# A change to a kernel

A Trainium2 kernel in Tile. Each change is traced through the code before it is run; then its result is given, and at the end why.

## The inputs

From the reference program:

~~~python
D_MODEL = 1024
BATCH = 1
SEQ = 256
DEPTH = 2
GRID_W = 64
CTX_LEN = 256
HEAD_DIM = 64
ROPE_THETA = 10000.0
A_HEADS = 8
A_KV_HEADS = 2
Q_BLOCK = 128
NA_HEADS = 8
NA_WIN_R = 8
NA_WIN_C = 16
ML_HEADS = 4
ML_HEAD_DIM = 128
ML_CHUNK = 64
N_BRANCH = 3
BRANCH_W = 512
N_GROUPS = 4
EXPERTS_PER_GROUP = 8
N_EXPERTS = N_GROUPS * EXPERTS_PER_GROUP
TOP_K = 2
D_EXPERT = 256
EPS = 1e-6
NEG_INF = -1e30
IN_SPLITS = (
    A_HEADS * HEAD_DIM, A_KV_HEADS * HEAD_DIM, A_KV_HEADS * HEAD_DIM,
    NA_HEADS * HEAD_DIM, NA_HEADS * HEAD_DIM, NA_HEADS * HEAD_DIM,
    ML_HEADS * ML_HEAD_DIM, ML_HEADS * ML_HEAD_DIM, ML_HEADS * ML_HEAD_DIM, ML_HEADS * ML_HEAD_DIM,
    2 * 2 * ML_HEADS,
    N_BRANCH * D_MODEL,
)
IN_WIDTH = sum(IN_SPLITS)
kernel_name = 'hybrid_gqa_natten_mlstm_hmoe_dit'
_drawn_inputs = setup_inputs
def setup_inputs(seed: int = 0) -> dict:
    key = jax.random.key(seed)
    ks = jax.random.split(key, 24)
    f32 = jnp.float32
    nrm = lambda k, shape, s: jax.random.normal(k, shape, f32) * s
    b_ml_i = nrm(ks[11], (DEPTH, 2, ML_HEADS), 0.1)
    b_ml_f = 3.0 + 3.0 * jax.random.uniform(ks[12], (DEPTH, 2, ML_HEADS), f32)
    return {
        'x': nrm(ks[0], (BATCH, SEQ, D_MODEL), 1.0),
        'c': nrm(ks[1], (BATCH, D_MODEL), 1.0),
        'ctx': nrm(ks[2], (BATCH, CTX_LEN, D_MODEL), 1.0),
        'c_ctx': nrm(ks[3], (D_MODEL,), 1.0),
        'w_mod': nrm(ks[4], (DEPTH, D_MODEL, 6 * D_MODEL), 0.5 * D_MODEL ** -0.5),
        'b_mod': nrm(ks[5], (DEPTH, 6 * D_MODEL), 0.02),
        'g_norm': 1.0 + nrm(ks[6], (DEPTH, 2, D_MODEL), 0.02),
        'w_in': nrm(ks[7], (DEPTH, D_MODEL, IN_WIDTH), D_MODEL ** -0.5),
        'b_merge': nrm(ks[8], (DEPTH, N_BRANCH, D_MODEL), 0.02),
        'g_qk': 1.0 + nrm(ks[9], (DEPTH, 4, HEAD_DIM), 0.02),
        'rpb': nrm(ks[10], (DEPTH, NA_HEADS, 2 * NA_WIN_R - 1, 2 * NA_WIN_C - 1), 0.1),
        'b_mlstm': jnp.stack([b_ml_i, b_ml_f], axis=2),
        'g_ml': 1.0 + nrm(ks[13], (DEPTH, ML_HEADS * ML_HEAD_DIM), 0.02),
        'w_branch': nrm(ks[14], (DEPTH, N_BRANCH, BRANCH_W, D_MODEL), BRANCH_W ** -0.5),
        'w_out': nrm(ks[15], (DEPTH, D_MODEL, D_MODEL), D_MODEL ** -0.5),
        'w_group': nrm(ks[16], (DEPTH, D_MODEL, N_GROUPS), D_MODEL ** -0.5),
        'b_group': nrm(ks[17], (DEPTH, N_GROUPS), 0.01),
        'w_router': nrm(ks[18], (DEPTH, D_MODEL, N_EXPERTS), D_MODEL ** -0.5),
        'b_router': nrm(ks[19], (DEPTH, N_EXPERTS), 0.01),
        'w_gate_up': nrm(ks[20], (DEPTH, N_EXPERTS, D_MODEL, 2 * D_EXPERT), D_MODEL ** -0.5),
        'w_down': nrm(ks[21], (DEPTH, N_EXPERTS, D_EXPERT, D_MODEL), D_EXPERT ** -0.5),
    }
def setup_inputs(seed=0):
    import zlib
    import numpy as np
    out = dict(_drawn_inputs(seed))
    spreads = {}
    factors = {'g_norm': 3.071,
     'b_merge': 8.0,
     'g_qk': 8.0,
     'rpb': 8.0,
     'g_ml': 8.0,
     'b_group': 8.0,
     'b_router': 7.69}
    for name, (base, spread) in spreads.items():
        noise = np.random.default_rng([zlib.crc32(name.encode()), seed]).standard_normal(out[name].shape)
        drawn = base * np.exp(spread * noise) if base else spread * noise
        out[name] = jnp.asarray(drawn.astype(out[name].dtype))
    for name, factor in factors.items():
        out[name] = (out[name] * factor).astype(out[name].dtype)
    return out
~~~

## The kernel

This version passes the check below. Parts that the changes do not touch are left out, as marked.

~~~python
from contextlib import ExitStack
import numpy as np
import concourse.bass as bass
import concourse.tile as tile
from concourse import mybir
from concourse._compat import with_exitstack
from concourse.masks import make_identity
F32 = mybir.dt.float32
F32R = mybir.dt.float32r
BF16 = mybir.dt.bfloat16
I32 = mybir.dt.int32
AF = mybir.ActivationFunctionType
ALU = mybir.AluOpType
AX = mybir.AxisListType
PSUM = bass.MemoryType.PSUM
DEPTH = 2
D = 1024
LAT = 256
CTX = 256
N = LAT + CTX
KT = D // 128
# ... lines 22 to 25 left out
CAP = 32
PTB = 3
A_ORDER = (0, 4, 1, 5, 2, 6, 3, 7)
class Slabs:
    def __init__(self, tiles, per):
        self.tiles, self.per = tiles, per
    def __getitem__(self, k):
        return self.tiles[k // self.per][:, k % self.per]
@with_exitstack
def tile_backbone(ctx: ExitStack, tc: tile.TileContext, T, out):
    nc = tc.nc
    const = ctx.enter_context(tc.tile_pool(name="const", bufs=1))
    slab = ctx.enter_context(tc.tile_pool(name="slab", bufs=1))
    wp = ctx.enter_context(tc.tile_pool(name="wp", bufs=1))
    tp = ctx.enter_context(tc.tile_pool(name="tp", bufs=1))
    ps = ctx.enter_context(tc.tile_pool(name="ps", bufs=1, space=PSUM))
    cnt = [0]
    def nm(p):
        cnt[0] += 1
        return f"{p}_{cnt[0]}"
    SB = {"h": 4, "mg": 2, "qkv": 6, "y": 3}
    def s8(tag, shape, dtype=F32):
        n = int(np.prod(shape))
        assert n <= 2048
        t = slab.tile([128, 2048], dtype, tag=tag, name=nm(tag), bufs=SB[tag])
        v = t[:, :n]
        if len(shape) == 2:
            v = v.rearrange("p (a b) -> p a b", b=shape[1])
        elif len(shape) == 3:
            v = v.rearrange("p (a b c) -> p a b c", b=shape[1], c=shape[2])
        return v
    def t2(shape, dtype=F32, tag="t2", bufs=4):
        return tp.tile([128] + list(shape), dtype, tag=tag, name=nm(tag), bufs=bufs)
    def bank(tag, bufs):
        return ps.tile([128, 512], F32, tag=tag, name=nm(tag), bufs=bufs)
    def pmm():
        return bank("mm", 4)
    def pat():
        return bank("at", 2)
    def ptr():
        return bank("tr", 1)
    def transposed(dst, src, use=None):
        dst, src = (x if isinstance(x, list) else [x] for x in (dst, src))
# ... lines 69 to 80 left out
    def a2(shape, dtype=F32):
        return t2(shape, dtype, tag="a2", bufs=4)
    stream = ["p"]
    def small(shape, dtype=F32, tag=None, bufs=1):
        n = int(np.prod(shape))
        w = max(n, 8)
        if tag is None:
            if n <= 8:
                tag, bufs, w = "s1" + stream[0], (12 if stream[0] == "p" else 2), 8
            else:
                tag, bufs, w = "sm" + stream[0], (7 if stream[0] == "p" else 4), 32
        t = tp.tile([128, w], dtype, tag=tag, name=nm(tag), bufs=bufs)
        v = t[:, :n]
        if len(shape) == 2:
            v = v.rearrange("p (a b) -> p a b", b=shape[1])
        elif len(shape) == 3:
            v = v.rearrange("p (a b c) -> p a b c", b=shape[1], c=shape[2])
        return v
# ... lines 99 to 103 left out
    ident = cst("ident", [128])
# ... lines 105 to 107 left out
    def load(name, shape, src, eng=None):
# ... lines 109 to 114 left out
    X = [None]
    def load_x(src, tag, nt, eng=nc.scalar):
        X[0] = slabs(tag, nt)
# ... lines 118 to 133 left out
    before = cst("before", [8, 8])
# ... lines 135 to 137 left out
    iota32 = load("iota32", [32], T["iota32"])
# ... lines 139 to 153 left out
    th = small([KT, 2])
    nc.scalar.activation(th, cT, AF.Tanh, bias=0.0, scale=0.5)
    c2 = small([KT, 2])
    nc.vector.scalar_tensor_tensor(c2, th, 1.0, cT, op0=ALU.add, op1=ALU.mult)
    nc.vector.tensor_scalar(cpad[:, 0:16].rearrange("p (k v) -> p k v", v=2), c2, 0.5, None, op0=ALU.mult)
    WB = 3
    def wraw(src, shape):
        t = wp.tile([128, 2048], F32, tag="wraw", name=nm("wraw"), bufs=WB)
        v = t[:, :shape[0] * shape[1]].rearrange("p (a b) -> p a b", b=shape[1])
        nc.sync.dma_start(v, src)
        return v
    def wsplit(w, shape):
        his, los = [], []
        pieces = []
        for t in (w if isinstance(w, list) else [w]):
            n = t.shape[1]
            hk = max(m for m in (4, 2, 1) if m * shape[1] <= 1024 and n % m == 0)
            pieces += [t[:, i:i + hk] for i in range(0, n, hk)]
        for src in pieces:
            hi = wp.tile([128, 1024], F32R, tag="whi", name=nm("whi"), bufs=3)
            lo = wp.tile([128, 1024], F32R, tag="wlo", name=nm("wlo"), bufs=3)
# ... lines 175 to 182 left out
    modT = [cst(f"modT{l}", [48, 2]) for l in range(DEPTH)]
    def mod_chunk(l, m, acc=pmm, w=None):
        if w is None:
            w = wraw(T["wmod"][l, m], [KT, 256])
        p = acc()
        for kk in range(2):
            for j in range(4):
                k = 2 * j + kk
                nc.tensor.matmul(
                    p[32 * j:32 * j + 32, :256], lhsT=cpad[:, 2 * k:2 * k + 32], rhs=w[:, k], start=(kk == 0), stop=(kk == 1))
        sb = t2([512])[:, :256]
        nc.scalar.copy(sb, p[:, :256])
        for i in range(2):
            nc.tensor.transpose(p[:, 256 + 128 * i:384 + 128 * i], sb[:, 128 * i:128 * i + 128], ident)
        dst = modT[l][:, 2 * m:2 * m + 2]
        view = p[:, 256:512].rearrange("p (t j v) -> p t v j", t=2, j=4)[:, :, 0:2]
        nc.vector.tensor_reduce(dst, view, axis=AX.X, op=ALU.add)
        nc.vector.tensor_tensor(
            out=dst, in0=dst, in1=bmod[:, l, 2 * m:2 * m + 2].unsqueeze(2).to_broadcast([128, 2, 2]), op=ALU.add)
    first = (0, 4, 1, 5, 2, 6, 3, 7)
    mods = [(0, m) for m in range(8, 24)] + [(1, m) for m in first] + [(1, m) for m in range(8, 24)]
    def mod_fill(n, acc=pmm, stop=0):
        for _ in range(n):
            if len(mods) > stop:
                mod_chunk(*mods.pop(0), acc)
    class Stats:
        def __init__(self, nt, split=True):
            self.nt, self.n, self.split, self.last = nt, 0, split, None
            self.acc = t2([512], tag="acc", bufs=1)
        def step(self, xk, pool=True):
            nt, acc = self.nt, self.acc
            if self.n == 0:
                nc.scalar.activation(acc[:, :nt], xk[:, :nt], AF.Square)
            else:
                sq = a2([512])
                nc.scalar.activation(sq[:, :nt], xk[:, :nt], AF.Square)
                if self.split and self.n == KT - 1:
                    self.last = sq
                else:
                    (nc.gpsimd if pool and self.n % 2 and self.n < KT - 1 else nc.vector).tensor_tensor(
                        out=acc[:, :nt], in0=acc[:, :nt], in1=sq[:, :nt], op=ALU.add)
            self.n += 1
# ... lines 225 to 247 left out
    def norm_scale(l, which, ks):
        part = 0 if which == 0 else 3
# ... lines 250 to 256 left out
    def modulate(l, which, k, A, dst, xk, r, nt):
        part = 0 if which == 0 else 3
        xn = a2([512])
        (nc.gpsimd if k % 2 else nc.vector).tensor_tensor(out=xn[:, :nt], in0=xk[:, :nt], in1=r[:, :nt], op=ALU.mult)
        for v_ in range(nt // 256):
# ... lines 262 to 278 left out
        return Slabs([s8(tag, [per, nq], dtype) for _ in range(KT // per)], per)
# ... lines 280 to 284 left out
    def mixers(l, need_ctx, xsrc, stats):
# ... lines 286 to 288 left out
        def scaled(ks, A=None):
# ... lines 290 to 296 left out
        def shifted(ks, A=None):
            A = norm_scale(l, 0, slice(ks[0], ks[-1] + 1)) if A is None else A
            for k in ks:
                hk = t2([512])
# ... lines 301 to 328 left out
        if l == 0:
# ... lines 330 to 342 left out
                nc.sync.dma_start(x.tiles[i // 2][:, 2 * (i % 2):2 * (i % 2) + 2], T["xT"][:, 2 * i:2 * i + 2])
            wm = {4: mod_w(4, "h")}
            w0 = wraw(win[12], [KT, 256])
# ... lines 346 to 357 left out
            pre_w = [split(w0, Slabs([s8("qkv", [KT, 256], F32R)], KT), Slabs([
                tp.tile([128, 4, 256], F32R, tag="PT", name=nm("wl"), bufs=PTB) for _ in range(2)], 4))]
# ... lines 360 to 399 left out
        def proj_t(src, ntt, wid=256):
# ... lines 401 to 417 left out
        def proj_f(src, nt, use, hh=hh, hl=hl):
# ... lines 419 to 461 left out
        def to_T(parts, H, dst, gain, lat_gain):
            for p in range(H // 2):
                q = pmm()
                for t in range(2 * len(parts)):
                    src = parts[t // 2][:, t % 2, 2 * p:2 * p + 2, :].rearrange("p h d -> p (h d)")
# ... lines 467 to 487 left out
        def attention(qT, kTv, vof, bias, yh, yl):
            def part(p, o, lat):
                k0, nkt = (0, 4) if lat else (2, 2)
                q0, nk = 128 * k0, 128 * nkt
                for qt in range(2):
                    PT = tp.tile([128, 2, 4, 128], F32, tag="PT", name=nm("PT"), bufs=PTB)
# ... lines 494 to 510 left out
                    for hf in range(2):
                        nc.vector.tensor_reduce(nmx[:, hf:hf + 1], S[hf], axis=AX.X, op=ALU.max, negate=True)
                    for hf in range(2):
                        nc.scalar.activation(
                            P[hf], S[hf], AF.Exp, bias=nmx[:, hf:hf + 1], scale=1.0, accum_out=sm[:, hf:hf + 1])
                    rs = small([2], tag="ars", bufs=3)
                    nc.vector.reciprocal(rs, sm)
                    for hf in range(2):
                        nc.vector.tensor_scalar(P[hf], P[hf], rs[:, hf:hf + 1], None, op0=ALU.mult)
                        if lat:
                            transposed(PT[:, hf], P[hf])
                    if not lat:
                        transposed([PT[:, 0, :nkt], PT[:, :, :nkt]], P)
                    for kt in range(nkt):
                        for hf in range(2):
                            nc.tensor.matmul(
                                o[64 * hf:64 * hf + 64, q], lhsT=vof(k0 + kt, p, hf), rhs=PT[:, hf, kt],
                                start=(kt == 0), stop=(kt == nkt - 1))
            for p in range(4):
                o = pao()
                part(p, o, True)
                if need_ctx:
                    part(p, o, False)
                split_psum(yh[:, p, :nq], yl[:, p, :nq], o[:, :nq])
        merged = []
        def gate(br, f, dst, p):
            nc.scalar.activation(dst, p, AF.Tanh, bias=hbm[:, l, br, f:f + 1], scale=0.5)
        def gates(br):
            G = slabs("qkv", nq)
# ... lines 540 to 542 left out
        def merge(br, yh, yl, G=None):
            for c in range(4):
                wb = wsplit(wraw(T["wbr"][l, br, c], [4, 256]), [4, 256])
                def branch(i, g):
                    f = 2 * c + i
                    bp = pmm()
                    cc = slice(128 * i, 128 * i + 128)
                    for k in range(4):
                        mm3(bp[:, :nq], wb[0][k][:, cc], wb[1][k][:, cc], yh[:, k, :nq], yl[:, k, :nq], k == 0, k == 3)
                    if br == 2:
                        if f == 0:
                            merged.append(slabs("mg", nq))
# ... lines 555 to 561 left out
                def use(i, p):
                    g = t2([512])
                    gate(br, 2 * c + i, g[:, :nq], p)
                    branch(i, g)
                if G is None:
                    proj_f(win[16 + 4 * br + c], nq, use)
                else:
                    for i in range(2):
                        branch(i, G[2 * c + i])
        kTM = s8("qkv", [4, N])
        qTM = s8("qkv", [4, N])
        shares = []
        def use_k(f, p, early):
            if not early:
                nc.scalar.activation(kTM[:, f], p, AF.Copy, scale=128 ** -0.5)
# ... lines 577 to 585 stand in the diff
            proj_f(win[10 + c], nq, lambda i, p: nc.scalar.copy(qTM[:, 2 * c + i, :nq], p))
        for f in shares:
            for v_ in range(2):
                c = slice(256 * v_, 256 * v_ + 256)
                nc.vector.tensor_scalar(kTM[:, f, c], kTM[:, f, c], shb[:, f, v_:v_ + 1], None, op0=ALU.add)
        vM = s8("qkv", [4, 512])
        banks, views = proj_t(T["winp"][l], 4, 272)
        pre = small([4, 16], tag="pre", bufs=1)
        for t in range(4):
            nc.vector.tensor_copy(vM[:, t, 0:256], views[t][:, 0:256])
            nc.vector.tensor_tensor(out=pre[:, t], in0=views[t][:, 256:272], in1=bml[:, l], op=ALU.add)
        banks, views = proj_t(win[9], 4)
        for b in range(2):
            nc.vector.tensor_copy(vM[:, 2 * b:2 * b + 2, 256:512], banks[b].rearrange("p (t c) -> p t c", t=2))
# ... lines 600 to 607 left out
        nc.scalar.activation(ab, ab, AF.Exp, bias=0.0, scale=-1.0)
        nc.scalar.activation(ab, ab, AF.Ln, bias=1.0, scale=1.0)
        nc.vector.tensor_scalar(lfv, fpre, 0.0, None, op0=ALU.min)
        nc.vector.tensor_sub(lf, lf, ab)
        parts = tp.tile([128, 4, 2, 3, 4], BF16, tag="lfp", name=nm("lfp"), bufs=1)
# ... lines 613 to 620 left out
        bc = pat()
        bcv = bc[:, :96].rearrange("p (t d i h) -> p t d i h", t=4, d=2, i=3)
        order = {0: [2, 3, 0, 1], 1: [3, 2, 1, 0]}
        for d in range(2):
            od = order[d]
            for n_, t in enumerate(od):
# ... lines 627 to 633 left out
        nc.vector.tensor_reduce(
            Bcv, bcv.rearrange("p t d i h -> p t d h i"), axis=AX.X, op=ALU.add)
# ... lines 636 to 638 left out
        yt = s8("mg", [4, N])
# ... lines 640 to 642 left out
        def gate_rows(h):
            nG[h] = tp.tile([128, 2, 512], F32, tag="PT", name=nm("nG"), bufs=PTB)
            for d in range(2):
                gp = pao()
                for t in range(4):
                    nc.tensor.matmul(
                        gp[:, 128 * t:128 * t + 128], lhsT=Gv[:, t, d, h:h + 1].to_broadcast([128, 128]),
                        rhs=ident, start=True, stop=True)
                nc.scalar.activation(nG[h][:, d], gp, AF.Copy, scale=-1.0)
# ... lines 652 to 655 left out
        def scan_tiles(h, lat):
# ... lines 657 to 694 left out
            for j in range(2):
# ... lines 696 to 698 left out
                PT = a2([512])
# ... lines 700 to 758 left out
        for c in range(2):
            banks, views = proj_t(win[7 + c], ntq)
            qk_chunk(banks, 4, slice(0, 256), 2, True, lambda p, c=c: qTB[:, 2 * c + p], False)
        flush()
        yhA, ylA = s8pair("qkv", nq)
        stream[0] = "a"
        attention(
            qTA, lambda p: kTA, lambda kt, p, hf: vA[:, kt, 64 * hf:64 * hf + 64], None, yhA, ylA)
        stream[0] = "p"
        yhM, ylM = s8pair("y", nq)
        def use_o(h, p):
            o = t2([512])
            nc.scalar.activation(o[:, :nq], p, AF.Tanh, bias=0.0, scale=0.5)
# ... lines 772 to 778 left out
        biases = [t2([8, 64], tag=tag, bufs=n) for tag, n in (("ropet", 1), ("kva", 2), ("kva", 2))]
        bi = [0]
        def bias(p, qt):
# ... lines 782 to 784 left out
            nc.gpsimd.tensor_tensor(out=b, in0=b, in1=cmask.unsqueeze(1).to_broadcast([128, 8, 64]), op=ALU.add)
            return b.rearrange("p (h j) c -> p h (j c)", h=2)
        yh, yl = s8pair("y", nq)
        attention(
            qTB, lambda p: kTB[:, p], lambda kt, p, hf: vB[:, kt, 128 * p + 64 * hf:128 * p + 64 * hf + 64],
            bias, yh, yl)
        stream[0] = "p"
        merge(0, yhA, ylA)
        w0 = []
        if not need_ctx:
            for c, tag in enumerate(['y', 'qkv']):
                w0.append(s8(tag, [KT, 256]))
                nc.sync.dma_start(w0[-1], T["wout"][l, c])
        merge(1, yh, yl, gates(1))
        load_x(xsrc, "qkv", nq)
        xT = X[0]
        mh = slabs("h", nq, F32R)
        ml = slabs("h", nq, F32R)
        for k in range(KT):
            nc.scalar.activation(mh[k][:, :nq], merged[0][k][:, :nq], AF.Copy, scale=0.5)
# ... lines 805 to 808 left out
        for c in range(4):
            wh, wl = wsplit(w0[c], [KT, 256]) if c < len(w0) else prep(T["wout"][l, c])
            for i in range(2):
                f = 2 * c + i
                p = pmm()
                cc = slice(128 * i, 128 * i + 128)
                for k in range(KT):
                    mm3(p[:, :nq], wh[k][:, cc], wl[k][:, cc], mh[k][:, :nq], ml[k][:, :nq], k == 0, k == KT - 1)
                for v_ in range(nq // 256):
                    s = slice(256 * v_, 256 * v_ + 256)
                    nc.vector.scalar_tensor_tensor(
                        xT[f][:, s], p[:, s], modT[l][:, 16 + f, v_:v_ + 1], xT[f][:, s], op0=ALU.mult, op1=ALU.add)
                st.step(xT[f])
                rt.step(xT[f], f)
        start_fetch(l, nq)
# ... lines 824 to 859 stand in the diff
            mt = tp.tile([128, 4, 256], F32, tag="PT", name=nm("mt"), bufs=PTB).rearrange("p a b -> p (a b)")
            w = mt[:, 0:288].rearrange("p (k e) -> p k e", e=36)
            nc.gpsimd.dma_start(w, T["wr"][l])
            br = mt[:, 936:972]
            nc.gpsimd.dma_start(br, T["br"][l].partition_broadcast(128))
            self.lg = mt[:, 0:144].rearrange("p (t e) -> p t e", e=36)
            self.A = norm_scale(l, 1, slice(0, KT))
            self.c = mt[:, 864:936].rearrange("p (v e) -> p v e", e=36)
            self.wA = []
            cp = pat()
            for v_ in range(nt // 256):
                wa = mt[:, 288 * (v_ + 1):288 * (v_ + 2)].rearrange("p (k e) -> p k e", e=36)
                nc.vector.tensor_tensor(
                    out=wa, in0=w, in1=self.A[:, :, v_:v_ + 1].to_broadcast([128, KT, 36]), op=ALU.mult)
                self.wA.append(wa)
                for k in range(KT):
                    nc.tensor.matmul(
                        cp[:, 36 * v_:36 * v_ + 36], lhsT=modT[l][:, 24 + k, v_:v_ + 1].to_broadcast([128, 128]),
                        rhs=w[:, k], start=(k == 0), stop=(k == KT - 1))
                nc.vector.tensor_tensor(out=self.c[:, v_], in0=cp[:, 36 * v_:36 * v_ + 36], in1=br, op=ALU.add)
        def step(self, xk, k):
            ntt = self.nt // 128
            for t in range(ntt):
                nc.tensor.matmul(
                    self.ps[:, 36 * t:36 * t + 36], lhsT=xk[:, 128 * t:128 * t + 128], rhs=self.wA[t // 2][:, k],
                    start=(k == 0 and t == 0), stop=(k == KT - 1 and t == ntt - 1))
        def finish(self, st):
# ... lines 887 to 889 left out
            nc.vector.tensor_tensor(
                out=lg, in0=self.ps[:, :36 * ntt].rearrange("p (t e) -> p t e", e=36),
                in1=r.unsqueeze(2).to_broadcast([128, ntt, 36]), op=ALU.mult)
            for v_ in range(self.nt // 256):
                c = slice(2 * v_, 2 * v_ + 2)
                nc.vector.tensor_tensor(
                    out=lg[:, c], in0=lg[:, c], in1=self.c[:, v_:v_ + 1].to_broadcast([128, 2, 36]), op=ALU.add)
            return self.lg
    def first_max(src, shape, iota_b, red_shape):
        mx = small(red_shape)
        nc.vector.tensor_reduce(mx, src, axis=AX.X, op=ALU.max)
        full = [128] + list(shape)
        eq = small(shape)
        nc.vector.tensor_tensor(out=eq, in0=src, in1=mx.unsqueeze(2).to_broadcast(full), op=ALU.is_equal)
        nc.vector.scalar_tensor_tensor(eq, eq, -64.0, iota_b, op0=ALU.mult, op1=ALU.add)
        ix = small(red_shape)
        nc.vector.tensor_reduce(ix, eq, axis=AX.X, op=ALU.min)
        nc.vector.tensor_tensor(out=eq, in0=eq, in1=ix.unsqueeze(2).to_broadcast(full), op=ALU.is_equal)
        return mx, eq
    def moe(l, nt, st, rt):
        xT = X[0]
        ntt = nt // 128
        ns = nt // 256
        lg = rt.finish(st)
        if l == 0:
            mod_fill(5)
# ... lines 916 to 918 left out
        iota4 = iota8[:, 0:4].unsqueeze(1).to_broadcast([128, ntt, 4])
        lgg = lg[:, :ntt, 0:4]
        gmx, goh = first_max(lgg, [ntt, 4], iota4, [ntt])
        le = t2([512])[:, :ntt * 32].rearrange("p (t g e) -> p t g e", t=ntt, g=4)
# ... lines 923 to 936 left out
        nc.vector.tensor_reduce(place, ge, axis=AX.X, op=ALU.add)
# ... lines 938 to 950 left out
        mt = tp.tile([128, 4, 256], F32, tag="PT", name=nm("mt"), bufs=PTB).rearrange("p a b -> p (a b)")
        rw = mt[:, 0:384].rearrange("p (t e) -> p t e", e=96)
        dw = mt[:, 384:512].rearrange("p (t e) -> p t e", e=32)
        key = rw[:, :ntt, 64:96]
# ... lines 955 to 959 left out
        nc.vector.tensor_reduce(pg, ge, axis=AX.X, op=ALU.add)
        m1 = small([ntt])
        nc.vector.tensor_reduce(m1, les, axis=AX.X, op=ALU.max)
# ... lines 963 to 967 left out
        nc.vector.tensor_reduce(den, pe, axis=AX.X, op=ALU.add)
# ... lines 969 to 974 left out
        whi = tp.tile([128, 4, 32], F32R, tag="hn", name=nm("dwh"), bufs=1)
# ... lines 976 to 985 left out
        nc.vector.tensor_reduce(mx, key, axis=AX.XY, op=ALU.max)
        mp = ptr()
        nc.tensor.matmul(mp[0:1, 0:128], lhsT=mx, rhs=ident, start=True, stop=True)
        mi = tp.tile([1, 8], I32, tag="mi", name=nm("mi"), bufs=1)
        nc.vector.tensor_reduce(mi[:, 0:1], mp[0:1, 0:128], axis=AX.X, op=ALU.max)
        r = st.rows(rt.r)
        hth, htl = [], []
# ... lines 993 to 995 left out
        for g in range(4):
            hk = []
# ... lines 998 to 1000 left out
            for i in range(ntt // 2):
# ... lines 1002 to 1008 left out
                split_psum(hth[i][:, :, c], htl[i][:, :, c], q.rearrange("p (j c) -> p j c", j=2))
        ys, Cs, ths = {}, {}, {}
        nxt = [None]
        def combine(q):
            if l == 0 and q == NQ - 1:
                nxt[0] = Stats(nt, False)
            for f in range(KT):
                p = pmm()
                for v_ in range(ns):
                    c = slice(256 * v_, 256 * v_ + 256)
                    for part in range(2):
                        nc.tensor.matmul(
                            p[:, c], lhsT=ys[q, v_][:, part, 128 * f:128 * f + 128], rhs=Cs[q][:, c],
                            start=(part == 0), stop=(part == 1))
                for v_ in range(ns):
                    c = slice(256 * v_, 256 * v_ + 256)
                    nc.vector.scalar_tensor_tensor(
                        xT[f][:, c], p[:, c], modT[l][:, 40 + f, v_:v_ + 1], xT[f][:, c], op0=ALU.mult, op1=ALU.add)
                if nxt[0] is not None:
                    nxt[0].step(xT[f])
                if l == DEPTH - 1 and q == NQ - 1 and f % 2 == 1:
                    emit(f - 1)
        def emit(f):
            nc.sync.dma_start(out[:, f:f + 2], xT.tiles[0][:, f:f + 2])
        def one_hots(o):
            if nt == N:
                t_ = wp.tile([128, 1024], F32R, tag="whi", name=nm("whi"), bufs=3)
            else:
                t_ = tp.tile([128, 1024], F32R, tag="PT", name=nm("S"), bufs=PTB)
            S = t_[:, :256 * ntt].rearrange("p (t e s) -> p t e s", t=ntt, e=8)
            for j in range(ntt):
                nc.vector.tensor_tensor(
                    out=S[:, j], in0=rw[:, j, 64 + 8 * o:72 + 8 * o].unsqueeze(2).to_broadcast([128, 8, CAP]),
                    in1=iotas.unsqueeze(1).to_broadcast([128, 8, CAP]), op=ALU.is_equal)
            return t_[:, :256 * ntt].rearrange("p (v t n) -> p v t n", t=2, n=256)
        def gather(S, v_, xe, k2):
            p = pmm()
            for k in (2 * k2, 2 * k2 + 1):
                for t in range(2):
                    for part, ht in enumerate((hth, htl)):
                        nc.tensor.matmul(
                            p[:, 256 * (k % 2):256 * (k % 2) + 256],
                            lhsT=ht[v_][:, t, 128 * k:128 * k + 128], rhs=S[:, v_, t],
                            start=(t == 0 and part == 0), stop=(t == 1 and part == 1))
            nc.scalar.copy(xe[:, 2 * k2:2 * k2 + 2], p.rearrange("p (k n) -> p k n", k=2))
        whs = tp.tile([128, 16], F32, tag="whs", name=nm("whs"), bufs=1)
        def scatter_mats(q):
            sx = t2([4, CAP], F32R)
            nc.vector.tensor_copy(sx[:96], id32[:96, 4 * q:4 * q + 4].unsqueeze(2).to_broadcast([96, 4, CAP]))
            sx = sx.rearrange("p e s -> p (e s)")
            if nt == N:
                C = wp.tile([128, 1024], F32R, tag="wlo", name=nm("wlo"), bufs=3)
            else:
                C = t2([512], F32R)
            Cs[q] = C
            kb = pao()
            nc.tensor.matmul(kb[:, :nt], lhsT=sx[64:96], rhs=rwT[64:96, :nt], start=True, stop=True)
            nc.vector.tensor_scalar(C[:, :nt], kb[:, :nt], iotap, None, op0=ALU.is_equal)
            wbk = pao()
            nc.tensor.matmul(wbk[:, :nt], lhsT=sx[0:64], rhs=rwT[0:64, :nt], start=True, stop=True)
            junk = t2([512])
            for v_ in range(ns):
                c = slice(256 * v_, 256 * v_ + 256)
                nc.vector.tensor_tensor_reduce(
                    junk[:, c], wbk[:, c], C[:, c].bitcast(F32), 0.5, 0.0, ALU.mult, ALU.add,
# ... lines 1074 to 1086 stand in the diff
            nc.vector.scalar_tensor_tensor(
                th[:, 0:256], th[:, 0:256], 1.0, gp[:, 0:256], op0=ALU.add, op1=ALU.mult)
            nc.vector.scalar_tensor_tensor(
                th[:, 256:512], th[:, 0:256], whs[:, 2 * q + v_:2 * q + v_ + 1], gp[:, 256:512],
                op0=ALU.mult, op1=ALU.mult)
            ths[q, v_] = th
        def act_T(q):
            p = ptr()
            for v_ in range(ns):
                for i in range(2):
                    c = 256 * v_ + 128 * i
                    nc.tensor.transpose(p[:, c:c + 128], ths[q, v_][:, 256 + 128 * i:384 + 128 * i], ident)
            aT = t2([ns, 2, 128], tag="kva", bufs=2)
# ... lines 1100 to 1118 stand in the diff
        gps = [pat() for _ in range(ns)]
        for hf in range(2):
            for k2 in (2 * hf, 2 * hf + 1):
                for v_ in range(ns):
                    gather(S, v_, xe[v_], k2)
            gate_up(0, xe, gps, range(4 * hf, 4 * hf + 4))
        for q in range(NQ):
            o = q // 2
            if q % 2 == 0 and o < 3:
                S = one_hots(o + 1)
                xe_next = []
            if q > 0:
                aT = act_T(q - 1)
                gps = [pat() for _ in range(ns)]
                gate_up(q, xe, gps)
            for v_ in range(ns):
                swiglu(q, v_, gps[v_])
            fetch_up(l, q + 2)
            fetch_down(l, q + 1)
            if q > 0:
                down(q - 1, aT)
                combine(q - 1)
            if q + 1 < NQ:
                scatter_mats(q + 1)
            if o < 3:
                if ns == 2 or q % 2 == 0:
                    xe_next.append(s8("y", [KT, 256]))
                for k2 in range(4) if ns == 2 else (2 * (q % 2), 2 * (q % 2) + 1):
# ... lines 1147 to 1224 stand in the diff
    sp = ctx.enter_context(tc.tile_pool(name="spill", bufs=1, space=bass.MemoryType.DRAM))
    xs = sp.tile([128, KT, N], F32, name="xs")
    for i in range(2):
        nc.scalar.dma_start(xs[:, 4 * i:4 * i + 4], X[0].tiles[i])
    st, rt = mixers(1, False, xs, st)
    moe(1, LAT, st, rt)
def _pack(inputs):
    a = {k: np.asarray(v) for k, v in inputs.items()}
    P = 128
    def kmaj(w):
        return np.ascontiguousarray(w.reshape(w.shape[0] // P, P, w.shape[1]).transpose(1, 0, 2))
    T = {}
    tok = np.concatenate([a["x"][0], a["ctx"][0]], axis=0)
    T["xT"] = kmaj(tok.T)
    T["cT"] = kmaj(np.stack([a["c"][0], a["c_ctx"]], axis=1))
# ... lines 1240 to 1243 left out
    T["gqkT"] = np.ascontiguousarray(np.concatenate([a["g_qk"], a["g_qk"]], axis=2).transpose(2, 0, 1))
# ... lines 1245 to 1249 left out
    rpb = np.stack([np.concatenate([rpb[:, :, :, 7 - r:11 - r] for r in (2 * qt, 2 * qt + 1)], axis=2)
                    for qt in range(2)], axis=2)
    T["rpb"] = np.ascontiguousarray(
        rpb.reshape(DEPTH, 4, 2, 2, P, 4, 64).transpose(0, 1, 3, 4, 2, 5, 6).reshape(DEPTH, 4, 2, P, 8, 64))
    T["wmod"] = np.ascontiguousarray(
# ... lines 1255 to 1265 left out
    wb = a["w_branch"].copy()
# ... lines 1267 to 1269 left out
    T["wr"] = np.ascontiguousarray(
        np.concatenate([a["w_group"], a["w_router"]], axis=2).reshape(DEPTH, KT, P, 36).transpose(0, 2, 1, 3))
    T["br"] = np.ascontiguousarray(np.concatenate([a["b_group"], a["b_router"]], axis=1))
    T["wgu"] = np.ascontiguousarray(
        a["w_gate_up"].reshape(DEPTH, 8, 4, KT, P, 512).transpose(0, 1, 3, 4, 2, 5))
    T["wdn"] = np.ascontiguousarray(
# ... lines 1276 to 1278 left out
def _constants():
    C = {}
# ... lines 1281 to 1283 left out
    ang = np.concatenate([row[:, None] * inv, col[:, None] * inv], axis=-1).astype(np.float32)
    cs = np.stack([np.cos(ang), np.sin(ang)], axis=1).astype(np.float32)
# ... lines 1286 to 1299 left out
    C["tri"] = np.ascontiguousarray(np.stack(
        [(p[:, None] <= p[None]), (p[:, None] >= p[None]), (p[:, None] % 32 == p[None]), (p[:, None] < p[None])],
        axis=1).astype(np.float32))
    C["iotas"] = np.tile(np.arange(CAP, dtype=np.float32) + 1024, (128, 1))
    C["iota32"] = np.tile(np.arange(32, dtype=np.float32), (128, 1))
# ... lines 1305 to 1307 left out
def kernel(**inputs):
# ... lines 1309 to 1312 left out
    T = {
# ... lines 1314 to 1322 left out
~~~

## The check

Each version is built for the chip and then run in the instruction-level simulator with its race detector on. The run must end, and the outputs must be finite and agree with the reference within bounds. A version can fail by a data race, a semaphore race, a deadlock, NaN or inf, wrong values, a read of memory that it has not written, or a refusal by the build. The simulator fills memory that was never written with NaN and refuses most reads of bytes that still belong to an earlier tile. Tile gives a tile its slot at its first write; tiles of one tag take their slots in the order in which the code first writes them, while other ready work may be reordered; a deadlock over slots is found when the kernel is built.

## Change 1, to the kernel above

~~~diff
--- before.py
+++ after.py
@@ -577,9 +577,18 @@
                 return
             nc.vector.scalar_tensor_tensor(kTM[:, f], p, 128 ** -0.5, r, op0=ALU.mult, op1=ALU.mult)
             shares.append(f)
+        held = []
+        if l == 1:
+            for tag in ("y", "y", "y"):
+                held.append(s8(tag, [KT, 256]))
+                nc.sync.dma_start(held[-1], T["wmod"][mods[len(held) - 1]])
         for c in range(2):
             if c < len(pre_w):
                 proj_f(pre_w[c], N, lambda i, p: use_k(2 * c + i, p, True), h0, l0)
+                for w in held:
+                    mod_chunk(*mods.pop(0), pat, w)
+                mod_fill(2 if held else 0)
+                held = []
             else:
                 proj_f(win[12 + c], N, lambda i, p: use_k(2 * c + i, p, False))
         for c in range(2):
@@ -824,36 +833,46 @@
         return st, rt
     fetched, slot_tags, lead = {}, [], []
     NQ = E_NUM // 4
+    pending = []
     def start_fetch(l, nt):
         fetched.clear()
         if nt == N:
             slot_tags[:] = ["qkv"] * 4 + ["wraw"] * 3
             fetch_up(l, 0, range(4))
         else:
-            slot_tags[:] = ["qkv"] * 4 + ["mg", "y"] + ["qkv"] + ["h"] * 2 + ["wraw"] * 2 + ["mg", "wraw"] + ["whi", "wlo"] * 3
+            slot_tags[:] = ["qkv"] * 4 + ["mg", "y"] + ["qkv"] + ["h"] * 2 + ["wraw"] * 2 + ["mg", "wraw"] + ["whi"] * 3
             fetch_up(l, 0)
             fetch_up(l, 1)
             fetch_down(l, 0)
-    def fetch_slot(src):
-        def slot(k):
-            tag = slot_tags.pop(0)
-            if tag not in ("mg", "y"):
-                slot_tags.append(tag)
-            if tag not in ("wraw", "whi", "wlo"):
-                return s8(tag, [k, 512])
-            t = wp.tile([128, k * 512], F32R if tag != "wraw" else F32, tag=tag, name=nm(tag), bufs=WB)
-            return (t.bitcast(F32) if tag != "wraw" else t).rearrange("p (a b) -> p a b", b=512)
-        h = 2 if slot_tags[0] in ("whi", "wlo") else 1
-        w = Slabs([slot(4 // h) for _ in range(h)], 4 // h)
+    def fetch_slot(tag, src):
+        w = Slabs([
+            s8(tag, [4, 512]) if tag in SB else wp.tile(
+                [128, 2048], F32, tag=tag, name=nm(tag), bufs=WB).rearrange("p (a b) -> p a b", b=512)], 4
+        ) if tag != "whi" else Slabs([
+            wp.tile([128, 1024], F32R, tag=t, name=nm(t), bufs=3).bitcast(F32).rearrange("p (a b) -> p a b", b=512)
+            for t in ("whi", "wlo")], 2)
         for i, t in enumerate(w.tiles):
             nc.sync.dma_start(t, src[:, w.per * i:w.per * i + w.per])
-        return w
+        return tag, w
+    def pump():
+        while pending and slot_tags:
+            key, src = pending.pop(0)
+            fetched[key] = fetch_slot(slot_tags.pop(0), src)
+    def take(key):
+        return fetched[key][1]
+    def give_back(key):
+        tag = fetched.pop(key)[0]
+        if tag not in ("mg", "y"):
+            slot_tags.append(tag)
+        pump()
     def fetch_up(l, q, ks=range(KT)):
         if q < NQ:
-            fetched.setdefault(("up", q), []).extend(fetch_slot(T["wgu"][l, q, k]) for k in ks)
+            pending.extend((("up", q, k), T["wgu"][l, q, k]) for k in ks)
+            pump()
     def fetch_down(l, q):
         if q < NQ:
-            fetched["down", q] = [[fetch_slot(T["wdn"][l, q, cc, kk]) for kk in range(2)] for cc in range(2)]
+            pending.extend((("down", q, cc, kk), T["wdn"][l, q, cc, kk]) for cc in range(2) for kk in range(2))
+            pump()
     class Router:
         def __init__(self, l, nt):
             self.l, self.nt, self.ps = l, nt, pat()
@@ -1074,13 +1093,14 @@
                     whs[:, 2 * q + v_:2 * q + v_ + 1])
         def gate_up(q, xe, gps, ks=range(KT)):
             for k in ks:
-                w = fetched["up", q][k]
+                w = take(("up", q, k))
                 for v_ in range(ns):
                     for e in range(4):
                         s0 = 128 * (q % 2) + CAP * e
                         nc.tensor.matmul(
                             gps[v_][CAP * e:CAP * e + CAP], lhsT=xe[v_][:, k, s0:s0 + CAP], rhs=w[e],
                             start=(k == 0), stop=(k == KT - 1))
+                give_back(("up", q, k))
         def swiglu(q, v_, gp):
             th = a2([512])
             nc.scalar.activation(th[:, 0:256], gp[:, 0:256], AF.Tanh, bias=0.0, scale=0.5)
@@ -1100,19 +1120,80 @@
             nc.scalar.copy(aT, p[:, 0:nt].rearrange("p (v a b) -> p v a b", v=ns, a=2))
             return aT
         def down(q, aT):
-            wd = fetched.pop(("down", q))
             for v_ in range(ns):
                 ys[q, v_] = s8("mg", [2, D], F32R)
             for cc in range(2):
                 c = slice(512 * cc, 512 * cc + 512)
+                wd = [take(("down", q, cc, kk)) for kk in range(2)]
                 for v_ in range(ns):
                     yp = pmm()
                     for kk in range(2):
                         for e in range(4):
                             nc.tensor.matmul(
                                 yp[CAP * e:CAP * e + CAP], lhsT=aT[:, v_, kk, CAP * e:CAP * e + CAP],
-                                rhs=wd[cc][kk][e], start=(kk == 0), stop=(kk == 1))
+                                rhs=wd[kk][e], start=(kk == 0), stop=(kk == 1))
                     split_psum(ys[q, v_][:, 0, c], ys[q, v_][:, 1, c], yp)
+                for kk in range(2):
+                    give_back(("down", q, cc, kk))
+        def overflow():
+            top = nc.values_load(mi[0:1, 0:1], min_val=0, max_val=2048,
+                                 skip_runtime_bounds_check_because="the key is 1024 + a rank below 512, or a rank")
+            with tc.If(top >= 1024 + CAP):
+                over = t2([512])[:, :ntt * 32].rearrange("p (t e) -> p t e", e=32)
+                nc.vector.tensor_scalar(over, key, float(1024 + CAP), None, op0=ALU.is_ge)
+                nc.vector.tensor_tensor(out=dw[:, :ntt], in0=dw[:, :ntt], in1=over, op=ALU.mult)
+                ec = mt[:, 512:544]
+                nc.vector.tensor_copy(ec, iota32)
+                def weights(src):
+                    w = tp.tile([128, 4, 256], F32, tag="PT", name=nm("wo"), bufs=PTB).rearrange("p a b -> p (a b)")[:, :512]
+                    nc.sync.dma_start(w, src.rearrange("o p n -> p (o n)"))
+                    return w
+                with tc.For_i(0, NQ, 1) as q4:
+                    one = bass.ds(q4, 1)
+                    for e in range(4):
+                        wq = small([32])
+                        nc.vector.tensor_scalar(wq, ec, 0.0, 0.5, op0=ALU.is_equal, op1=ALU.mult)
+                        nc.vector.tensor_scalar(ec, ec, -1.0, None, op0=ALU.add)
+                        pickd = t2([512])[:, :ntt * 32].rearrange("p (t e) -> p t e", e=32)
+                        nc.vector.tensor_tensor(
+                            out=pickd, in0=dw[:, :ntt], in1=wq.unsqueeze(1).to_broadcast([128, ntt, 32]), op=ALU.mult)
+                        wt = small([ntt])
+                        nc.vector.tensor_reduce(wt, pickd, axis=AX.X, op=ALU.add)
+                        for t in range(ntt):
+                            gp = pat()
+                            for k in range(KT):
+                                q = ptr()
+                                c = slice(128 * k, 128 * k + 128)
+                                for part, ht in enumerate((hth, htl)):
+                                    nc.tensor.matmul(
+                                        q[:, :128], lhsT=ht[t // 2][:, t % 2, c].bitcast(F32), rhs=ident,
+                                        start=(part == 0), stop=(part == 1))
+                                hk = a2([512])[:, :128]
+                                nc.vector.tensor_copy(hk, q[:, :128])
+                                nc.tensor.matmul(
+                                    gp, lhsT=hk, rhs=weights(T["wgu"][l, one, k, :, e]), start=(k == 0), stop=(k == KT - 1))
+                            th = t2([512])
+                            nc.scalar.activation(th[:, 0:256], gp[:, 0:256], AF.Tanh, bias=0.0, scale=0.5)
+                            nc.vector.scalar_tensor_tensor(
+                                th[:, 0:256], th[:, 0:256], 1.0, gp[:, 0:256], op0=ALU.add, op1=ALU.mult)
+                            nc.vector.scalar_tensor_tensor(
+                                th[:, 256:512], th[:, 0:256], wt[:, t:t + 1], gp[:, 256:512], op0=ALU.mult, op1=ALU.mult)
+                            q = ptr()
+                            for i in range(2):
+                                nc.tensor.transpose(q[:, 128 * i:128 * i + 128], th[:, 256 + 128 * i:384 + 128 * i], ident)
+                            aT = a2([512])[:, :256]
+                            nc.scalar.copy(aT, q[:, 0:256])
+                            for cc in range(2):
+                                w0 = [weights(T["wdn"][l, one, cc, kk, :, e]) for kk in range(2)]
+                                for f in range(4):
+                                    p = pmm()
+                                    for kk in range(2):
+                                        nc.tensor.matmul(
+                                            p[:, :128], lhsT=w0[kk][:, 128 * f:128 * f + 128],
+                                            rhs=aT[:, 128 * kk:128 * kk + 128], start=(kk == 0), stop=(kk == 1))
+                                    x = xT[4 * cc + f][:, 128 * t:128 * t + 128]
+                                    nc.vector.scalar_tensor_tensor(
+                                        x, p[:, :128], modT[l][:, 40 + 4 * cc + f, t // 2:t // 2 + 1], x, op0=ALU.mult, op1=ALU.add)
         S = one_hots(0)
         xe = [s8("y", [KT, 256]) for _ in range(ns)]
         scatter_mats(0)
@@ -1147,78 +1228,12 @@
                     gather(S, len(xe_next) - 1, xe_next[-1], k2)
                 if q % 2 == 1:
                     xe = xe_next
+            if q == 0:
+                overflow()
         down(NQ - 1, act_T(NQ - 1))
         combine(NQ - 1)
         if l == 0:
             lead.append((prep(T["win"][1, 12]), norm_scale(1, 0, slice(0, KT))))
-            for _ in range(5):
-                w = s8("qkv", [KT, 256])
-                nc.sync.dma_start(w, T["wmod"][mods[0]])
-                mod_chunk(*mods.pop(0), pat, w)
-        top = nc.values_load(mi[0:1, 0:1], min_val=0, max_val=2048,
-                             skip_runtime_bounds_check_because="the key is 1024 + a rank below 512, or a rank")
-        with tc.If(top >= 1024 + CAP):
-            over = t2([512])[:, :ntt * 32].rearrange("p (t e) -> p t e", e=32)
-            nc.vector.tensor_scalar(over, key, float(1024 + CAP), None, op0=ALU.is_ge)
-            nc.vector.tensor_tensor(out=dw[:, :ntt], in0=dw[:, :ntt], in1=over, op=ALU.mult)
-            ec = mt[:, 512:544]
-            nc.vector.tensor_copy(ec, iota32)
-            hT = Slabs([s8("mg", [4, N]) for _ in range(2)], 4)
-            for t in range(ntt):
-                for k in range(KT):
-                    q = ptr()
-                    c = slice(128 * k, 128 * k + 128)
-                    nc.tensor.matmul(q[:, :128], lhsT=hth[t // 2][:, t % 2, c].bitcast(F32), rhs=ident, start=True, stop=False)
-                    nc.tensor.matmul(q[:, :128], lhsT=htl[t // 2][:, t % 2, c].bitcast(F32), rhs=ident, start=False, stop=True)
-                    nc.vector.tensor_copy(hT[k][:, 128 * t:128 * t + 128], q[:, :128])
-            with tc.For_i(0, NQ, 1) as q4:
-                for e in range(4):
-                    g0, g1 = (wraw(
-                        T["wgu"][l, bass.ds(q4, 1), 4 * hf:4 * hf + 4, :, e].rearrange("o k p n -> p (o k) n"), [4, 512])
-                        for hf in range(2))
-                    w0 = wraw(T["wdn"][l, bass.ds(q4, 1), :, :, :, e].rearrange("o c k p n -> p (o c k) n"), [4, 512])
-                    wq = small([32])
-                    nc.vector.tensor_scalar(wq, ec, 0.0, 0.5, op0=ALU.is_equal, op1=ALU.mult)
-                    nc.vector.tensor_scalar(ec, ec, -1.0, None, op0=ALU.add)
-                    pickd = t2([512])[:, :ntt * 32].rearrange("p (t e) -> p t e", e=32)
-                    nc.vector.tensor_tensor(
-                        out=pickd, in0=dw[:, :ntt], in1=wq.unsqueeze(1).to_broadcast([128, ntt, 32]), op=ALU.mult)
-                    wt = small([ntt])
-                    nc.vector.tensor_reduce(wt, pickd, axis=AX.X, op=ALU.add)
-                    aT = s8("y", [2, 512])
-                    for t in range(ntt):
-                        gp = pat()
-                        for k in range(KT):
-                            nc.tensor.matmul(
-                                gp, lhsT=hT[k][:, 128 * t:128 * t + 128], rhs=(g0, g1)[k // 4][:, k % 4],
-                                start=(k == 0), stop=(k == KT - 1))
-                        th = t2([512])
-                        nc.scalar.activation(th[:, 0:256], gp[:, 0:256], AF.Tanh, bias=0.0, scale=0.5)
-                        nc.vector.scalar_tensor_tensor(
-                            th[:, 0:256], th[:, 0:256], 1.0, gp[:, 0:256], op0=ALU.add, op1=ALU.mult)
-                        nc.vector.scalar_tensor_tensor(
-                            th[:, 256:512], th[:, 0:256], wt[:, t:t + 1], gp[:, 256:512], op0=ALU.mult, op1=ALU.mult)
-                        q = ptr()
-                        for i in range(2):
-                            nc.tensor.transpose(q[:, 128 * i:128 * i + 128], th[:, 256 + 128 * i:384 + 128 * i], ident)
-                        nc.scalar.copy(aT[:, :, 128 * t:128 * t + 128], q[:, 0:256].rearrange("p (a b) -> p a b", a=2))
-                    for f in range(KT):
-                        p = pmm()
-                        for kk in range(2):
-                            nc.tensor.matmul(
-                                p[:, :nt], lhsT=w0[:, 2 * (f // 4) + kk, 128 * (f % 4):128 * (f % 4) + 128], rhs=aT[:, kk, :nt],
-                                start=(kk == 0), stop=(kk == 1))
-                        for v_ in range(nt // 256):
-                            c = slice(256 * v_, 256 * v_ + 256)
-                            nc.vector.scalar_tensor_tensor(
-                                xT[f][:, c], p[:, c], modT[l][:, 40 + f, v_:v_ + 1], xT[f][:, c], op0=ALU.mult, op1=ALU.add)
-            if nxt[0] is not None:
-                nxt[0].n = 0
-                for f in range(KT):
-                    nxt[0].step(xT[f])
-            else:
-                for f in range(0, KT, 2):
-                    emit(f)
         return nxt[0]
     st, rt = mixers(0, True, T["xT"], None)
     st = moe(0, N, st, rt)
~~~

### Trace

1. The diff, hunk by hunk.
- Mixers: with `l == 1`, three `s8("y", [KT, 256])` tiles receive `wmod` DMAs, are consumed by `mod_chunk(..., pat, w)` after `proj_f(pre_w[c])`, and `mod_fill(2)` follows.
- Fetching: `pending`, `pump`, `take` and `give_back` replace the rotating tag list. Tags are qkv, mg, y, h, wraw and whi with wlo.
- `gate_up` and `down` take keys and give them back after their matmuls.
- `overflow()` is new. It runs inside `tc.If`, with weights in tag `"PT"` (bufs `PTB`), `a2`, `t2`, `pat`, `ptr` and `pmm` tiles.
- The call moves to the end of trip `q == 0`. The old block at the end of `moe`, its re-run of Stats and its second `emit` go, as do the five mod chunks there.

2. Modulation chunks. Do the held tiles match the popped indices? `mods[len(held) - 1]` is evaluated after the append, giving 0, 1, 2, and `mods.pop(0)` removes the same three in order. Two more follow through `mod_fill(2)`, so five in all, as in the removed lines. `mods` starts layer 1's second part at `m = 8`, column 16, whose first printed reader is `modT[l][:, 16 + f, ...]` in the `wout` loop. That comes after this point. `norm_scale(1, 0, ...)` reads from the `first` chunks, and these precede. Tag y has 3 slots and three tiles; layer 0's `xe` tiles have had their last read. Users of y in the left-out lines cannot be counted. On the printed lines this closes.

3. Fetch queue, layer 0. `slot_tags` holds 4 qkv and 3 wraw. `X` is two qkv tiles of width 512, so 4 + 2 = 6 = `SB["qkv"]`. `fetch_up(0, 0, range(4))` takes the four qkv tags. The remaining requests for `("up", 0, 4..7)`, `up 1` and `down 0` stand in left-out lines. If they follow in consumption order, seven requests get tags and the eighth waits in `pending`. The first `give_back(("up", 0, 0))` then pumps it before `take(("up", 0, 7))`. In the loop, trip q appends `up q+2` and then `down q+1`, and trip q+1 consumes `up q+1` and `down q`. The queue is in consumption order, and `down` takes two keys at most. No missing key is met.

4. Fetch queue, layer 1. Tags: 4 qkv, mg, y, qkv, 2 h, 2 wraw, mg, wraw, 3 whi = 16. `up 0` and `up 1` take all sixteen, and `down 0` waits. qkv: 5 fetched + 1 for `X` (width 256, one slab) = 6. y: 1 fetched + `xe` + `xe_next` = 3. mg: both tags belong to `("up", 0, 4)` and `("up", 1, 3)`, are never re-added, and both are consumed before `down(0)` writes `ys`. A whi request takes one whi and one wlo of 1024 columns each, 3 of each in all. Layer 1 takes its one-hots and `C` from PT and t2, so nothing else holds those slots there. This closes too.

5. Arithmetic of the moved overflow. `dw` is multiplied by `over` in place at q = 0. Do later trips read `dw`? `one_hots` reads `rw[:, j, 64 + 8 * o:...]` and `scatter_mats` reads `rwT`, both other bytes. `ec = mt[:, 512:544]` lies past `dw`, 384:512. `xT` is updated before the combines, and each is an addition; `nxt[0]` is made and stepped only in `combine(NQ - 1)`, after the overflow, so Stats sees the final values. `emit` likewise happens later. The removed re-run is not needed.

6. Operands of `overflow`. `T["wgu"][l, one, k, :, e]` is [1, 128, 512], rearranged to [128, 512]; `wdn` with `one, cc, kk` likewise. The transposing matmul has an fp32 `lhsT` of 128 columns and `ident`, with the two parts accumulated in one `ptr` bank. `gp` lies in a `pat` bank over eight k while `ptr` is evacuated between. Different banks, and the group in `gp` is not cleared by `start` in `ptr`: the Trainium skill's page on PSUM limits that clearing to the bank written. Fine.

7. Small pools at the end of trip q = 0. a2 has 4 slots. `ths[0, v_]` is an a2 tile that lives until `act_T(0)` in trip 1: two in layer 0, one in layer 1. `hk` and `aT` fit in the rest. t2 has 4: in layer 1 `Cs[0]` and `Cs[1]` are live; `pickd` and `th` fit. Both `gps` banks were last read by `swiglu`.

8. Tag PT, bufs 3: who is live when `overflow()` is traced? In layer 0 `one_hots` takes tag whi since `nt == N`. So only the moe's `mt` (holding `rw`, `dw`, `key`, `ec`) is live, and the Router's `mt` has been read for the last time. Two slots are left. The peak inside is `w0 = [weights(...) for kk in range(2)]`, two tiles. Layer 0 fits exactly.

9. Layer 1. `nt == 256`, so `ns = 1` and `S` is `tp.tile([128, 1024], F32R, tag="PT", ...)`. At q = 0, `S = one_hots(1)`. Its readers with `ns == 1` are `for k2 in (2 * (q % 2), 2 * (q % 2) + 1)`: trip 0 reads it for k2 = 0, 1, and trip 1 for k2 = 2, 3 with the same `S`, as the guard `q % 2 == 0` is false then. `if q == 0: overflow()` stands between. So `S` is live across the call. `mt` is live as well: `rw` is read by `one_hots(2)` in trip 2. Held: 2 of 3; left: 1.

10. The single slot inside the loop. For `gp`, each `weights(...)` tile is read by one matmul and released, so one slot turns over. Then `w0[0]` takes the slot. `w0[1]` must be written by its DMA into a PT slot. `w0[0]` is released after its last reader, the f = 3, kk = 0 matmul. Before that on TensorE stands f = 0, kk = 1, which reads `w0[1]`, and `p` for f = 0 is closed only by it. With four `mm` banks the kk = 0 matmuls of f = 0..3 might conceivably be pulled ahead, so is that an escape? Slots could then turn over only if the scheduler split all four groups ahead of the waiting one. In traced order, f = 0's second matmul blocks.

11. Could `S` be released early instead, by moving trip 1's gathers ahead of the overflow? A gather begins with `p = pmm()`, tag mm. The overflow's `pmm()` tiles come earlier in the code and so must be written first. Moreover the If body is scheduled as one unit, and nothing from outside goes into it. `mt` cannot be released either, since `key` and `dw` are read inside. No third holder exists that could go away.

12. Is the branch avoided when no expert overflows? The slots are assigned when the kernel is built, and the body of `tc.If` is traced regardless of the value of `top`. The inputs do not matter.

13. Ranking. The fetch queue, the modulation order and the sums close. The shortage in layer 1 does not: `mt`, `S`, `w0[0]` and `w0[1]` need four PT slots where `PTB = 3`. The forecast is a slot deadlock found at the build, before any value is computed; the only reservation is the reordering named in step 10.

Verdict before the run: it deadlocks (chance of passing: 9 in 100).

### Result

The version deadlocked.

~~~text
DeadlockException: Deadlock detected!
Tile wraw_1825_8430 (needed by I-8431, InstDMACopy from kernel.py::855) is waiting for a slot of tag 'wraw' of pool 'wp' (bufs=3); all of that tag's slots are held by wraw_1148_6410, wraw_1149_6420, wraw_1150_6430.
Tile qkv_1822_8400 (needed by I-8401, InstDMACopy from kernel.py::855) is waiting for a slot of tag 'qkv' of pool 'slab' (bufs=6); all of that tag's slots are held by qkv_1002_5610, qkv_1003_5611, qkv_1141_6340, qkv_1142_6350, qkv_1143_6360, qkv_1151_6440.
Tile a2_1171_6542 (needed by I-6514, BassTileConditionalBlock from kernel.py::1141) is waiting for a slot of tag 'a2' of pool 'tp' (bufs=4); only 2 of that tag's slots are held (by a2_1153_6447, a2_1154_6451), but this control-flow block can't start until as many are free as its body uses.
If the tiles on a line above must be live at the same time, raise bufs= for their tag or give some of them another tag.
  line 1333, in kernel: with tile.TileContext(nc, schedule_with_timeline_sim=True) as tc:
~~~

## Trying a fix

The third line of the message blocks the conditional block on tag a2. Of its 4 slots, a2_1153 and a2_1154 are held; the tiles before a2_1171 count back to layer 0's two `ths[0, v_]` of `swiglu`, against `hk`, the body's first a2 tile. They are read by `act_T(0)` in trip 1, whose `ptr()` bank must be written after the body's. `if q == 0: overflow()` closes that circle; wraw_1825 and qkv_1822 wait on fetches consumed beyond it. The body needs more than 2 a2 slots at its start, though few are live together, so its rotating PT weights likely claim all 3 while `mt` holds one. The repair tried here is an entry point before `ths`, `S` and `Cs` exist, and weights outside PT. Before `one_hots(0)` supplies the first, a2 the second.

~~~diff
--- before.py
+++ after.py
@@ -1146,5 +1146,5 @@
                 nc.vector.tensor_copy(ec, iota32)
                 def weights(src):
-                    w = tp.tile([128, 4, 256], F32, tag="PT", name=nm("wo"), bufs=PTB).rearrange("p a b -> p (a b)")[:, :512]
+                    w = a2([512])
                     nc.sync.dma_start(w, src.rearrange("o p n -> p (o n)"))
                     return w
@@ -1195,4 +1195,5 @@
                                     nc.vector.scalar_tensor_tensor(
                                         x, p[:, :128], modT[l][:, 40 + 4 * cc + f, t // 2:t // 2 + 1], x, op0=ALU.mult, op1=ALU.add)
+        overflow()
         S = one_hots(0)
         xe = [s8("y", [KT, 256]) for _ in range(ns)]
@@ -1229,6 +1230,4 @@
                 if q % 2 == 1:
                     xe = xe_next
-            if q == 0:
-                overflow()
         down(NQ - 1, act_T(NQ - 1))
         combine(NQ - 1)
~~~

Before `one_hots(0)` no `ths`, `S`, `Cs` or `gps` is held, so all 4 a2 slots can empty. Each weight needs 512 columns, exactly one a2 tile; the body's peak is `aT` plus two `w0` tiles, or `hk` plus one weight. `mt` may keep its PT slot. All additions to `xT` still precede the final combine. The risk lies in left-out lines: a small, t2 or bank tile live across the new entry, or another slot cycle in layer 1's fetches. Chance of passing: 77 in 100.

The patched version gave wrong values.

~~~text
output 0 (1, 256, 1024): relative error 1.948e-01 (under 2e-2 is asked for); farthest at (0, 32, 441): 4.777132987976074 for -7.323697090148926
~~~

### A second try, on top of the first

The build now succeeds: the slot deadlock is gone, and wrong values it hid show. The sums do not depend on when overflow adds to `xT`, but `ec = mt[:, 512:544]` is a write into the shared `mt` before the loop instead of after it. Columns 512 to 1023 of `mt` are exactly the 512 columns that `rwT[:, :nt]` needs, and `scatter_mats` still reads `rwT`. Its allocation is in left-out lines, so this alias is likely, not shown; it would corrupt 32 tokens' keys and weights. The old code wrote `ec` after the last `scatter_mats`. If the alias holds, `ec` needs bytes of its own. A similar slip: `held` loads by `mods[...]` but pops after `proj_f`, whose left-out body may pop chunks. Popping at the load ties each tile to its chunk.

~~~diff
--- before.py
+++ after.py
@@ -581,11 +581,11 @@
         if l == 1:
             for tag in ("y", "y", "y"):
-                held.append(s8(tag, [KT, 256]))
-                nc.sync.dma_start(held[-1], T["wmod"][mods[len(held) - 1]])
+                held.append((mods.pop(0), s8(tag, [KT, 256])))
+                nc.sync.dma_start(held[-1][1], T["wmod"][held[-1][0]])
         for c in range(2):
             if c < len(pre_w):
                 proj_f(pre_w[c], N, lambda i, p: use_k(2 * c + i, p, True), h0, l0)
-                for w in held:
-                    mod_chunk(*mods.pop(0), pat, w)
+                for m, w in held:
+                    mod_chunk(*m, pat, w)
                 mod_fill(2 if held else 0)
                 held = []
@@ -1143,5 +1143,5 @@
                 nc.vector.tensor_scalar(over, key, float(1024 + CAP), None, op0=ALU.is_ge)
                 nc.vector.tensor_tensor(out=dw[:, :ntt], in0=dw[:, :ntt], in1=over, op=ALU.mult)
-                ec = mt[:, 512:544]
+                ec = t2([512])[:, :32]
                 nc.vector.tensor_copy(ec, iota32)
                 def weights(src):
~~~

With `ec` in a t2 tile, the branch writes only `dw` in `mt`, which no printed later line reads. `ec` holds one of four t2 slots through the dynamic loop; `pickd` and `th` fit in the other three, and `over` dies first. Each held weight tile keeps its own index even if a projection pops chunks. The doubt is the alias, which rests on left-out lines; another stale value would leave the error. Chance of passing: 70 in 100.

The patched version passed the check.

The patched version passed, though it was not run on a chip. It cures the deadlock. The value error is gone too, with the `ec` move and the early pop together. Both rest on guesses at left-out lines, so the alias is not proven. Nor is it shown that the deadlock hid the wrong values, since change 1 never ran: the first try, which moved the block again, may have made them. "exactly the 512 columns that `rwT[:, :nt]` needs" holds only in layer 0; in layer 1 `nt` is 256. Given up: the block no longer follows trip 0's work.

## Why change 1 failed

The rule that decides the deadlock is the message's own: here, for tag `a2`, the control-flow block can't start until as many slots are free as its body uses. Tiles of one tag are first written in code order, so the holders' reader could not pass the body. Before the change the block stood after the last combine, where no tile of a trip was still held.

The wrong values have a rule of their own. Scratch columns inside a shared tile are free only while those bytes hold no value that is still to be read, and an index taken from a list with its entry left in place names the popped entry only if nothing pops in between. The removed lines kept both: `ec` was written at the end, and each chunk's load stood directly before its pop. Whether `PT` would have fallen short was not run.

On a chip. The build stops while the instructions are being ordered, so no program exists and nothing reaches a chip.

The trace in hindsight. The forecast of a deadlock was right. The reason was wrong: steps 9, 10 and 13 blame `PT` in layer 1, while the message stops at `a2`, with two holders, as in layer 0.

Step 7 is false in "`hk` and `aT` fit in the rest". It counts live tiles, but two free slots were refused for the whole block. Its `t2` count for layer 1 rests on the same reasoning and is not settled. Step 13 names the wrong shortage, which does not show its count of four `PT` tiles to be false. The patched version takes no `PT` tile in the body, so that count and step 8's fit stay open.

Step 11's argument, with `ptr` for `pmm`, is what pins `ths`.

Step 5 checks `ec` against `dw` alone and leaves open who else uses the rest of `mt`. Step 2 takes the list as untouched between load and pop, across `proj_f`, whose body is left out. One of these may hide the value fault. Step 3 rested on left-out lines as well.

To carry over. When a control-flow block moves, list for each tag its body uses the tiles held across it, and compare the free slots with what the whole body needs, not with the tiles that seem live at one point. Where too few are free, check that the last readers of enough holders can run before the block. Then check every byte the block uses as scratch against the values that are written there before it and read after it.
